# A change to a kernel

A Trainium2 kernel in raw Bass. Each change is traced through the code before it is run; then its result is given, and at the end why.

## The inputs

From the reference program:

~~~python
D_MODEL = 1024
BATCH = 1
SEQ = 128
DEPTH = 4
DEC_BATCH = 1
DEC_SEQ = 256
PAST_LEN = 128
GRID_W = 64
N_MIXERS = 3
N_ATTN_LAYERS = (DEPTH + 2) // 3
N_CONV_LAYERS = (DEPTH + 1) // 3
N_HGRN_LAYERS = DEPTH // 3
N_MOD = 9
N_NORMS = 6
D_FF = 2816
FFN_RES = 0.5
ATTN_HEADS = 16
ATTN_KV_HEADS = 4
ATTN_GROUPS = ATTN_HEADS // ATTN_KV_HEADS
HEAD_DIM = 64
ATTN_DIM = ATTN_HEADS * HEAD_DIM
WINDOW = 128
BLOCK = 128
ATTN_SCALE = HEAD_DIM ** -0.5
ROPE_BASE = 10000.0
ROPE_PAIRS_PER_AXIS = HEAD_DIM // 4
CONV_WIDTH = 3
HGRN_HEADS = 8
HGRN_DK = 128
HGRN_DV = D_MODEL // HGRN_HEADS
HGRN_FD = HGRN_HEADS * HGRN_DK
CHUNK = 16
EPS = 1e-6
kernel_name = 'hybrid_diffusion_prefix_trunk_step'
_drawn_inputs = setup_inputs
def setup_inputs(seed: int = 0) -> dict:
    key = jax.random.key(seed)
    ks = jax.random.split(key, 24)
    nrm = lambda k, shape, s: jax.random.normal(k, shape, jnp.float32) * s
    D = D_MODEL
    qkv_dim = ATTN_DIM + 2 * ATTN_KV_HEADS * HEAD_DIM
    return {
        'x_prompt': nrm(ks[0], (BATCH, SEQ, D), 1.0),
        'x_sample': nrm(ks[1], (DEC_BATCH, DEC_SEQ, D), 1.0),
        'cache_k': nrm(ks[2], (DEC_BATCH, N_ATTN_LAYERS, PAST_LEN, ATTN_KV_HEADS, HEAD_DIM), 1.0),
        'cache_v': nrm(ks[3], (DEC_BATCH, N_ATTN_LAYERS, PAST_LEN, ATTN_KV_HEADS, HEAD_DIM), 1.0),
        'state_hgrn': nrm(ks[4], (DEC_BATCH, N_HGRN_LAYERS, 2, HGRN_HEADS, HGRN_DK, HGRN_DV), 0.5),
        'c': nrm(ks[5], (DEC_BATCH, D), 1.0),
        'c_ctx': nrm(ks[6], (D,), 1.0),
        'w_ada': nrm(ks[7], (DEPTH, D, N_MOD * D), 0.5 * D ** -0.5),
        'b_ada': nrm(ks[8], (DEPTH, N_MOD * D), 0.01),
        'norm_g': 1.0 + nrm(ks[9], (DEPTH, N_NORMS, D), 0.05),
        'w_ffn_in': nrm(ks[10], (DEPTH, 2, D, 2 * D_FF), D ** -0.5),
        'w_ffn_out': nrm(ks[11], (DEPTH, 2, D_FF, D), D_FF ** -0.5),
        'w_attn_qkv': nrm(ks[12], (N_ATTN_LAYERS, D, qkv_dim), D ** -0.5),
        'w_attn_o': nrm(ks[13], (N_ATTN_LAYERS, ATTN_DIM, D), ATTN_DIM ** -0.5),
        'attn_sink': nrm(ks[14], (N_ATTN_LAYERS, ATTN_HEADS), 1.0),
        'w_conv_in': nrm(ks[15], (N_CONV_LAYERS, D, 3 * D), D ** -0.5),
        'conv_w': nrm(ks[16], (N_CONV_LAYERS, CONV_WIDTH, D), CONV_WIDTH ** -0.5),
        'conv_b': nrm(ks[17], (N_CONV_LAYERS, D), 0.01),
        'w_conv_out': nrm(ks[18], (N_CONV_LAYERS, D, D), D ** -0.5),
        'w_hgrn_in': nrm(ks[19], (N_HGRN_LAYERS, D, 3 * HGRN_FD + 2 * D), D ** -0.5),
        'hgrn_lb': nrm(ks[20], (2, DEPTH, HGRN_FD), 1.0),
        'hgrn_norm_g': 1.0 + nrm(ks[21], (N_HGRN_LAYERS, HGRN_DV), 0.05),
        'w_hgrn_out': nrm(ks[22], (N_HGRN_LAYERS, D, D), D ** -0.5),
    }
def setup_inputs(seed=0):
    import zlib
    import numpy as np
    out = dict(_drawn_inputs(seed))
    spreads = {}
    factors = {'state_hgrn': 8.0, 'attn_sink': 8.0, 'conv_b': 22.205, 'hgrn_norm_g': 17.066}
    for name, (base, spread) in spreads.items():
        noise = np.random.default_rng([zlib.crc32(name.encode()), seed]).standard_normal(out[name].shape)
        drawn = base * np.exp(spread * noise) if base else spread * noise
        out[name] = jnp.asarray(drawn.astype(out[name].dtype))
    for name, factor in factors.items():
        out[name] = (out[name] * factor).astype(out[name].dtype)
    return out
~~~

## The kernel

This version passes the check below. Parts that the changes do not touch are left out, as marked.

~~~python
from contextlib import ExitStack
import numpy as np
import concourse.bass as bass
from concourse import mybir
F32 = mybir.dt.float32
F32R = mybir.dt.float32r
I32 = mybir.dt.int32
ALU = mybir.AluOpType
ACT = mybir.ActivationFunctionType
AX_X = mybir.AxisListType.X
P = 128
D = 1024
DC = D // P
TP, TS = 128, 256
T = TP + TS
NT = T // P
# ... lines 17 to 29 left out
LEVELS = 7
CREDIT = 4
RAW, RING, H2 = 4, 6, 4
# ... lines 33 to 69 left out
    for lv in range(5):
# ... lines 71 to 81 left out
def build(nc, ins, outs, n_sub=12):
# ... lines 83 to 112 left out
    def hgrn_column(p):
        kind, head = hgrn_block(p)
        return HGRN_COLUMNS.index(kind) * D + head * P
    def mixer_blocks(s):
# ... lines 117 to 119 left out
        elif sub_kind[s] == "conv":
# ... lines 121 to 129 left out
    for s in range(N_SUB):
# ... lines 131 to 133 left out
        for ph in mine:
            ph.block0, ph.use0 = at, list(uses)
            at += 4 * ph.groups
            if ph.kind != "qkv":
                uses = [u + (ph.groups if ph.kind != "hgrn" else
                             sum(hgrn_bank(p) == j for p in range(4 * ph.groups))) for j, u in enumerate(uses)]
# ... lines 140 to 156 left out
        return {f + 1: u for f, u in sums_of(s).items()}
    def slabs_at(s, f):
        u0, u1 = units_of[s]
# ... lines 160 to 166 stand in the diff
                direct_units.append(u)
                continue
            for k in range(DC):
# ... lines 170 to 172 left out
    def ada_src(u, k):
        return W["w_ada"][u // N_MOD, k * P:(k + 1) * P, (u % N_MOD) * D:(u % N_MOD + 1) * D]
# ... lines 175 to 180 left out
    def place(name, shape, dt, offset=None):
        size = int(np.prod(shape[1:])) * 4
        size = (size + 31) // 32 * 32
        if offset is None:
# ... lines 185 to 200 left out
    h_hi = place("h_hi", [P, DC, T], F32R)
# ... lines 202 to 204 left out
    w_hi = place("w_hi", [P, RING, D], F32R)
    w_lo = place("w_lo", [P, RING, D], F32R)
# ... lines 207 to 246 left out
    psum = [psum_stack.enter_context(nc.psum_tensor(f"bank{n}", [P, 512], F32)) for n in range(8)]
# ... lines 248 to 251 left out
    w_hi_made, w_lo_made, block_done = sem("w_hi_made"), sem("w_lo_made"), sem("block_done")
# ... lines 253 to 255 left out
    ada_first_in = [sem(f"ada_first_in{n}") for n in range(2 * DC)]
    fold_made, sums_made = sem("fold_made"), sem("sums_made")
    ada_used, rows_copied, rows_made = sem("ada_used"), sem("rows_copied"), sem("rows_made")
    ada_turned, mods_made = sem("ada_turned"), sem("mods_made")
# ... lines 260 to 274 left out
    def need(eng, signal, n):
        if n > 0:
            eng.wait_ge(signal, n)
# ... lines 278 to 281 left out
    ada_first = [put(f"ada_first{n}", [P, D]) for n in range(2 * DC)]
# ... lines 283 to 335 left out
    LOW = 5
# ... lines 337 to 367 left out
    def evacuated(eng, s, p):
        bank = hgrn_bank(p)
        eng.wait_ge(bank_free[bank], phases[s][0].use0[bank] + hgrn_uses(p) + 2)
# ... lines 371 to 376 left out
    woven_made = per_slot("woven_made")
    k_init, v_turned, vt_copied = per_slot("k_init"), per_slot("v_turned"), per_slot("vt_copied")
    Q_STEPS, K_STEPS, T_STEPS, SCORE_STEPS = 2 + 2 * LEVELS + 2, 2 * LEVELS, LEVELS + 1, LEVELS + 1
    q_step, k_step, t_step, scr_done, merged = (
# ... lines 381 to 423 left out
    def pe_attn(pe, s, first_two, in_block, out_part, ada_half, ada_turn):
        mm = nc.tensor.matmul
        a, mi, b0 = attn_number(s), mixer_number(s), first_block[s]
# ... lines 427 to 453 left out
        def rotate(n):
# ... lines 455 to 462 left out
            mm(psum[rope_bank(n)][:, 0:TS], stat, qkv[:, src, TP:T], start=True, stop=True).then_inc(rope_rot, 1)
        def scores(j):
# ... lines 465 to 481 left out
            for x, half in enumerate(halves):
                mm(psum[2 * x][:, T:T + P], q[x][0], kd[half, g, 0:TP], start=True, stop=True).then_inc(score_done, 1)
# ... lines 484 to 518 left out
        def unit_half(u, half):
            def slab(n):
                pe.wait_ge(ada_first_in[half * (DC // 2) + n], 2 * 16)
# ... lines 522 to 524 left out
            else:
                pe.wait_ge(rows_copied, direct_units.index(u) + 1)
# ... lines 527 to 550 left out
        pe.wait_ge(mods_made, units_end[s])
# ... lines 552 to 580 left out
        a, mi, b0 = attn_number(s), mixer_number(s), first_block[s]
# ... lines 582 to 659 left out
        a, b0 = attn_number(s), first_block[s]
# ... lines 661 to 726 left out
    def gp_attn(gp, s):
        G = nc.gpsimd
        a, mi = attn_number(s), mixer_number(s)
        def cosine(n):
            kind, i = ROPE_ORDER[n]
            gp.wait_ge(rope_rot, ROPE * a + n + 1)
            if kind == "k":
                gp.wait_ge(k_dup_copied, KVH * a + i + 1)
            G.tensor_tensor(rope_dst(n), rope_dst(n), cos_t, ALU.mult).then_inc(rope_cos, 1)
        def low_part(c):
            gp.wait_ge(mix_hi_made, DC * mi + c + 1)
            G.tensor_tensor(o_lo[:, c, :], tmp[:, 2 + c % 2, :], o_hi[:, c, :].bitcast(F32),
                            ALU.subtract).then_inc(o_lo_made, 1)
        gp.wait_ge(attn_in, 16 * 5 * (a + 1))
# ... lines 741 to 786 left out
    def gp_mix(gp, ph, i):
        G = nc.gpsimd
        if ph.kind == "conv_g":
            for j in range(4):
                c = 4 * i + j
                gp.wait_ge(mix_hi_made, DC * mixer_number(ph.s) + c + 1)
# ... lines 793 to 810 left out
    def sp_hgrn_start(sp, s):
        sp.wait_ge(block_done, phases[s][0].block0 + 1)
        sp.dma_start(hg_mask[:, :, :].rearrange("p l q -> p (l q)"), ins["k_masks"]).then_inc(mask_in, 16)
        sp.wait_ge(mods_made, units_end[s])
# ... lines 815 to 832 left out
    def pe_hgrn(pe, s, first_two, in_block, out_part):
        mm = nc.tensor.matmul
        ph = phases[s][0]
        def diagonal(z, i):
# ... lines 837 to 839 left out
            for t in range(NT):
                for g in range(4):
                    rows = slice(t * P + 32 * g, t * P + 32 * g + 32)
                    for d in range(DIRS):
                        last = mm(psum[SCORE + z][32 * g:32 * g + 32, 32 * t:32 * t + 32], hg_kr[z][:, d, rows],
                                  hg_q[:, 2 * i + z, rows], start=(d == 0), stop=(d == 1), tile_position=(0, 32 * g))
            last.then_inc(scr_done[z], 1)
        def turn_v(z, i):
            evacuated(pe, s, SLOTS * i + 6 + z)
            need(pe, st_copied[z], i)
# ... lines 850 to 853 left out
        def level(z, i, lv):
            if lv < LOW:
                pe.wait_ge(woven_made[z], LOW * i + lv + 1)
            else:
                pe.wait_ge(k_step[z], K_STEPS * i + 2 * lv)
            pe.wait_ge(q_step[z], Q_STEPS * i + 2 + 2 * lv)
            if lv < LOW:
                b = 1 << lv
                if lv == 0:
                    pe.wait_ge(diag_copied[z], i + 1)
                need(pe, merged[z], LOW * i + lv)
                out = psum[SCORE + z][:, level_cols(lv)]
                for t in range(NT):
                    for g in range(4):
                        first = t * P + 32 * g
                        last = mm(out[32 * g:32 * g + 32, 32 * t:32 * t + 32], hg_m[z][:, first:first + 32],
                                  woven(hg_qp[z], first, 32, b), start=True, stop=True, tile_position=(0, 32 * g))
                last.then_inc(scr_done[z], 1)
                return
            b = 1 << lv
            need(pe, o_step[z], i)
            for t in range(NT):
                for n in range(P // b):
                    d = n % 2
                    m = n + 1 - 2 * d
                    last = mm(psum[OUT + z][n * b:(n + 1) * b, t * P + m * b:t * P + (m + 1) * b],
                              hg_kr[z][:, d, t * P + n * b:t * P + (n + 1) * b],
                              query(z, d)[:, t * P + m * b:t * P + (m + 1) * b],
                              start=True, stop=True, tile_position=(0, n * b))
            last.then_inc(scr_done[z], 1)
        def across(z, i):
            pe.wait_ge(k_step[z], K_STEPS * (i + 1))
            pe.wait_ge(q_step[z], Q_STEPS * i + 2 + 2 * LEVELS)
            pe.wait_ge(diag_copied[z], i + 1)
            pe.wait_ge(merged[z], LOW * (i + 1))
            for d in range(DIRS):
                mm(psum[SCORE + z][:, d * P:(d + 1) * P], hg_kr[z][:, d, (1 + d) * P:(2 + d) * P],
# ... lines 891 to 895 left out
        def end_state(z, i):
            pe.wait_ge(kt_copied[z], i + 1)
            vt = values_of(2 * i + z)
            for d in range(DIRS):
                last = mm(psum[BYTOKEN + z][:, d * P:(d + 1) * P], far_keys(2 * i + z)[:, d, :], vt[:, 0, :],
                          start=True, stop=True)
            last.then_inc(st_done[z], 1)
        def output(z, i):
# ... lines 904 to 908 left out
            mm(out[:, 0:P], vt[:, 0, :], sc[:, 0:P], start=True, stop=True)
            for d in range(DIRS):
                mm(out[:, P:T], hg_in[z][:, d, :], query(z, d)[:, P:T], start=(d == 0), stop=False,
                   skip_group_check=True)
            for t in range(1, NT):
                mm(out[:, t * P:(t + 1) * P], vt[:, t, :], sc[:, t * P:(t + 1) * P],
                   start=False, stop=False, skip_group_check=True)
                d = 2 - t
                last = mm(out[:, t * P:(t + 1) * P], vt[:, NT - t, :], x[:, d, :],
                          start=False, stop=True, skip_group_check=True)
            last.then_inc(o_done[z], 1)
        def norm_sums(z, i):
            pe.wait_ge(o_gated[z], i + 1)
            for t in range(NT):
                last = mm(psum[OUT + z][:, T + t:T + t + 1], hg_q[:, 2 * i + z, t * P:(t + 1) * P], ones[:, 0:1],
                          start=True, stop=True)
            last.then_inc(o_var[z], 1)
        def norm_spread(z, i):
            pe.wait_ge(o_dg_made[z], i + 1)
            mm(psum[OUT + z][:, 0:T], ones[:, :], hg_v[:, 2 * i + z, :], start=True, stop=True).then_inc(o_spread[z], 1)
        def step(i, k):
# ... lines 930 to 932 left out
            for z in range(2):
                if k < LEVELS:
                    level(z, i, k)
                elif k == LEVELS:
                    across(z, i)
                elif k == LEVELS + 1:
                    end_state(z, i)
            for z in range(2):
                if k == 0 and i > 0:
                    norm_sums(z, i - 1)
                elif k == 2 and i > 0:
                    norm_spread(z, i - 1)
                elif k == 3:
                    turn_v(z, i)
                elif k == LEVELS + 1:
                    output(z, i)
        for p in range(1, in_blocks[s]):
            if p == 1:
                first_two(s, (0, 1))
                pe.wait_ge(mods_made, units_end[s])
                continue
            bank = hgrn_bank(p)
            pe.wait_ge(bank_free[bank], ph.use0[bank] + hgrn_uses(p) + 1)
            in_block(ph.block0 + p, bank)
# ... lines 957 to 968 left out
        for c in range(DC - TAIL):
            out_part(c, (1, 2))
            for z in range(2):
                if c == 0:
                    norm_sums(z, last_pair)
                elif c == 1:
# ... lines 975 to 979 left out
    def act_hgrn(act, s, split):
# ... lines 981 to 983 left out
        act.wait_ge(mods_made, units_end[s])
        def evacuate(p):
            kind, h = hgrn_block(p)
            bank = hgrn_bank(p)
            act.wait_ge(block_done, ph.block0 + p + 1)
            if kind == "v":
                A(hg_v[:, h, :], psum[bank][:, 0:T], ACT.Copy).then_inc(bank_free[bank], 1)
            else:
                if p >= 2:
                    evacuated(act, s, p - 2)
                A(tmp[:, p % 2, :], psum[bank][:, 0:T], ACT.Sigmoid).then_inc(sig_made, 1)
        def keys(z, i):
            need(act, kr_turned[z], i)
# ... lines 997 to 1000 left out
        def weave(z, i, lv):
            if lv == 0:
# ... lines 1003 to 1008 stand in the diff
            act.wait_ge(scr_done[z], SCORE_STEPS * i + 1)
            need(act, s_copied[z], 5 * i)
# ... lines 1011 to 1015 left out
        def scores(z, i):
            sc = hg_q[:, 2 * i + z, :]
            act.wait_ge(scr_done[z], SCORE_STEPS * i + 1 + LEVELS)
            A(sc, psum[OUT + z][:, 0:T], ACT.Copy).then_inc(s_copied[z], 1)
            act.wait_ge(merged[z], LOW * (i + 1))
# ... lines 1021 to 1029 left out
        def end_state(z, i):
            act.wait_ge(st_done[z], i + 1)
            need(act, state_stored[z], 16 * i)
# ... lines 1033 to 1040 left out
        def step(i, k):
            for z in range(2):
                if k == 0:
                    diagonal(z, i)
                elif k == 3:
                    values(z, i)
                elif k == LEVELS - 1:
                    scores(z, i)
                elif k == LEVELS:
                    far(z, i)
                elif k == LEVELS + 1:
                    end_state(z, i)
                elif k == LEVELS + 2 and i + 1 < PAIRS:
                    keys(z, i + 1)
                    weave(z, i + 1, 0)
            for z in range(2):
                if k == LEVELS + 1 and i >= 0:
                    squares(z, i)
                elif k == 3 and i > 0:
                    high_part(z, i - 1)
        for p in range(in_blocks[s]):
# ... lines 1062 to 1066 left out
            split(ph.block0 + p + 6)
            i, k = slot_of(p)
            if i >= 0 and k < LOW - 1:
# ... lines 1070 to 1096 left out
    def dve_hgrn(dve, s, split):
# ... lines 1098 to 1100 left out
        def evacuate(p):
# ... lines 1102 to 1105 left out
            bank, sig, freed = psum[hgrn_bank(p)][:, 0:T], tmp[:, p % 2, :], bank_free[hgrn_bank(p)]
# ... lines 1107 to 1110 left out
            elif kind == "q":
                V.scalar_tensor_tensor(out=hg_q[:, h, :], in0=bank, scalar=P ** -0.5, in1=sig,
                                       op0=ALU.mult, op1=ALU.mult).then_inc(freed, 1)
            else:
                V.tensor_tensor(hg_g[:, h, :], bank, sig, ALU.mult).then_inc(freed, 1)
        def queries(z, i):
            need(dve, o_done[z], i)
# ... lines 1118 to 1121 left out
        def level(z, i, lv):
            h = 2 * i + z
            dve.wait_ge(scr_done[z], SCORE_STEPS * i + 2 + lv)
            dve.wait_ge(q_step[z], Q_STEPS * i + 2 + 2 * lv)
            if lv > 0:
                dve.wait_ge(t_step[z], T_STEPS * i + 1 + lv)
            for d in range(DIRS):
                part = halves(query(z, d), 1 << lv)[:, :, 1 - d]
                V.tensor_tensor(part, part, decay(z, d, h, lv, d), ALU.mult).then_inc(q_step[z], 1)
        def merge(z, i, lv):
            if lv == 0:
                dve.wait_ge(diag_copied[z], i + 1)
            need(dve, merged[z], LOW * i + lv)
# ... lines 1135 to 1137 left out
        def far(z, i):
            dve.wait_ge(kr_turned[z], i + 1)
            dve.wait_ge(t_step[z], T_STEPS * (i + 1))
# ... lines 1141 to 1166 left out
        def step(i, k):
# ... lines 1168 to 1170 left out
            for z in range(2):
                if k == 1 and i > 0:
                    norm_diagonal(z, i - 1)
                elif k == LEVELS:
                    far(z, i)
                elif k == LEVELS + 2 and i + 1 < PAIRS:
                    queries(z, i + 1)
            for z in range(2):
                if k < LEVELS:
                    level(z, i, k)
            for z in range(2):
                if k < LOW:
# ... lines 1183 to 1185 left out
                elif k == 2 and i > 0:
                    norm_output(z, i - 1)
        for p in range(in_blocks[s]):
# ... lines 1189 to 1197 left out
            split(ph.block0 + p + 6)
# ... lines 1199 to 1202 left out
            for z in range(2):
                make(z, last_pair)
    def gp_hgrn_core(gp, s):
# ... lines 1206 to 1218 stand in the diff
                                    ALU.mult).then_inc(t_step[z], 1)
            else:
                gp.wait_ge(t_step[z], T_STEPS * i + 1 + lv)
# ... lines 1222 to 1227 stand in the diff
        def norm_root(z, i):
            gp.wait_ge(var_read[z], i + 1)
            G.tensor_tensor(hg_r[z][:, 4:4 + NT], hg_r[z][:, 0:NT], m_half, ALU.pow).then_inc(root_made[z], 1)
        def low_part(z, i):
            h = 2 * i + z
            gp.wait_ge(mix_hi_made, DC * mi + h + 1)
            G.tensor_tensor(o_lo[:, h, :], tmp[:, 2 + z, :], o_hi[:, h, :].bitcast(F32),
                            ALU.subtract).then_inc(o_lo_made, 1)
        for i in range(PAIRS):
# ... lines 1237 to 1242 stand in the diff
                    elif lv == 3 and i > 0:
                        low_part(z, i - 1)
        for make in (norm_root, low_part):
# ... lines 1246 to 1263 left out
    def _(sp):
        def load_block(b):
            need(sp, w_lo_made, b - RAW + 1)
# ... lines 1267 to 1271 left out
        def load_ada(u, k):
# ... lines 1273 to 1276 left out
                sp.wait_ge(fold_made, 2 * (n - DC // 2 + 1))
            sp.dma_start(ada_raw[:, n % (DC // 2), :], ada_src(u, k)).then_inc(ada_landed[n % (DC // 2)], 16)
# ... lines 1279 to 1287 stand in the diff
            sp.dma_start(g_dram[s].rearrange("g c p -> p (g c)"), g_out[:, :, :].rearrange("p g c -> p (g c)"),
                         allow_slow_non_contiguous=True).then_inc(g_written, 16)
        def read_gains(s):
            sp.wait_ge(g_written, 16 * (s + 1))
            need(sp, og_made, 2 * NT * s)
            src = g_dram[s:s + 1].rearrange("s g c p -> s (g c p)").to_broadcast([P, 2 * D])
            sp.dma_start(g_rows[:, :, :].rearrange("p g d -> p (g d)"), src).then_inc(g_landed, 16)
        def sub_layer(s):
            b0 = first_block[s]
            slabs = {}
            if sub_kind[s] == "ffn":
                for f in range(FC):
                    for n, slab in enumerate(slabs_at(s, f)):
                        slabs.setdefault(at_a(f) + 3 + n, []).append(slab)
            for b in range(n_blocks(s)):
                if s > 0 or b >= 4:
                    load_block(b0 + b)
                for u, k in slabs.get(b, ()):
# ... lines 1306 to 1314 left out
                elif b == (3 if sub_kind[s] == "attn" else 12):
                    sp_core_start(sp, s)
                elif sub_kind[s] == "hgrn" and b % SLOTS == 4 and b > 2 * SLOTS:
# ... lines 1318 to 1326 left out
            if sub_kind[s] == "hgrn":
                for z in range(2):
                    sp.wait_ge(scr_done[z], SCORE_STEPS * (PAIRS - 1) + 1 + LOW)
            read_gains(s)
            if sub_kind[s] == "hgrn":
# ... lines 1332 to 1338 stand in the diff
                            (CB, 8, W["conv_b"].rearrange("l (r p) -> (l r) p", p=P)),
                            (CC, 8, W["c"].rearrange("b (r p) -> (b r) p", p=P)),
# ... lines 1341 to 1361 left out
    def _(pe):
        mm = nc.tensor.matmul
        def in_block(b, bank):
            pe.wait_ge(w_lo_made, b + 1)
            out = psum[bank][:, 0:T]
            for k in range(DC):
                wh = w_hi[:, b % RING, k * P:(k + 1) * P]
                wl = w_lo[:, b % RING, k * P:(k + 1) * P]
                mm(out, wh, h_hi[:, k, :], start=(k == 0), stop=False)
                mm(out, wh, h_lo[:, k, :], start=False, stop=False)
                last = mm(out, wl, h_hi[:, k, :], start=False, stop=(k == DC - 1))
            last.then_inc(block_done, 1)
        def first_blocks(s, banks):
            b0, n = first_block[s], 2 * NT * (s + 1)
            for pair in range(DC // 2):
                pe.wait_ge(h_low_made if pair < 2 else h_high_made, n - 1 + pair % 2)
                rest = slice(P, T)
                for j, bank in enumerate(banks):
                    if pair == 0:
                        pe.wait_ge(w_lo_made, b0 + j + 1)
                    for k in (2 * pair, 2 * pair + 1):
                        for w in (w_hi, w_lo):
                            mm(psum[bank][:, rest], w[:, (b0 + j) % RING, k * P:(k + 1) * P], h_hi[:, k, rest],
                               start=False, stop=False, skip_group_check=True)
            for half in (1, 0):
                pe.wait_ge(h_lo_made, (NT - 1) * (2 * (s + 1) - half))
                pe.wait_ge(h_lo_last, 2 * (s + 1) - half)
                for j, bank in enumerate(banks):
                    for k in range(4 * half, 4 * half + 4):
                        last = mm(psum[bank][:, 0:T], w_hi[:, (b0 + j) % RING, k * P:(k + 1) * P], h_lo[:, k, :],
                                  start=False, stop=(k == 3), skip_group_check=True)
                    if half == 0:
# ... lines 1394 to 1406 stand in the diff
            out = psum[2 * t + n][:, :]
            mm(out, hi[:, tokens(t)], w_hi[:, b % RING, columns(n)], start=opens, stop=False)
            mm(out, hi[:, tokens(t)], w_lo[:, b % RING, columns(n)], start=False, stop=False)
            return mm(out, lo[:, tokens(t)], w_hi[:, b % RING, columns(n)], start=False, stop=closes)
# ... lines 1411 to 1419 left out
        def out_block(s, c, b, tiles=range(NT)):
            pe.wait_ge(w_lo_made, b + 1)
# ... lines 1422 to 1435 left out
        def out_tail(s, chunks, b):
# ... lines 1437 to 1439 left out
            for t in range(NT):
                for n, i in late_last if t == 0 else order:
                    if t == 0 and n == 0:
                        pe.wait_ge(w_lo_made, b + i + 1)
# ... lines 1444 to 1448 left out
                    elif i == TAIL - 1:
# ... lines 1450 to 1452 left out
            if e < N_SUB:
                turn_normed(e, 1)
                if sub_kind[s] == "ffn":
                    pe.wait_ge(a_read, FC * (ffn_number(s) + 1))
                    pe.wait_ge(b_read, FC * (ffn_number(s) + 1))
                    need(pe, mods_made, units_end[s])
# ... lines 1459 to 1462 left out
        def ada_half(half, bank, slab):
            for n in range(DC // 2):
                k = (half % 2) * (DC // 2) + n
                for q in range(4):
                    last = mm(psum[bank][32 * q:32 * q + 32, 0:ADA_COLS], cond[:, k, :],
# ... lines 1468 to 1470 left out
        def fold_columns(u, bank):
            pe.wait_ge(sums_made, sum_number[u])
            need(pe, mods_made, u)
            parts = fold_sums[:, :, :].rearrange("p g (c r) -> p r c g", r=4)
            for r in range(4):
                out = psum[bank][32 * r:32 * r + 32, T:T + 2 * DC].rearrange("p (c g) -> p c g", g=2)
                last = mm(out, quad, parts[:, r], start=True, stop=True, tile_position=(0, 32 * r))
            last.then_inc(ada_turned, 1)
        def ada_turn(u, bank):
            pe.wait_ge(rows_made, direct_units.index(u) + 1)
            for c in range(2):
                out = psum[bank][:, 0:16].rearrange("p (q c g) -> p c q g", c=2, g=2)[:, c]
                last = mm(out, ada_rows[:, c * P:(c + 1) * P], sel, start=True, stop=True)
            last.then_inc(ada_turned, 1)
# ... lines 1485 to 1490 left out
        def ffn(s):
            b0, n0 = first_block[s], FC * ffn_number(s)
            folds = folds_of(s)
            for f in range(FC):
# ... lines 1495 to 1506 left out
                if f in folds and f < FC - 1:
                    pe.wait_ge(mods_made, folds[f] + 1)
            out_tail(s, range(FC - TAIL, FC), b0 + at_o(FC - TAIL))
        def mixer(s):
# ... lines 1511 to 1517 left out
            if sub_kind[s] == "attn":
                pe_attn(pe, s, first_blocks, in_block, out_part, ada_half, ada_turn)
# ... lines 1520 to 1523 left out
            for p in range(n_in):
                if p == 1:
                    first_blocks(s, (0, 1))
                elif p > 1:
# ... lines 1528 to 1534 left out
        def turn(n, source, rows):
            bank = n % 4
            if n >= 4:
                pe.wait_ge(turn_copied_v if n % 2 == 0 else turn_copied_a, (n - 4) // 2 + 1)
            nc.tensor.transpose(psum[bank][:, 0:rows], source, base_k[0:rows, 0:rows]).then_inc(turn_done, 1)
        pe.wait_ge(consts_in, 16)
        pe.wait_ge(vec_in, 16 * 11)
        for n, rows in enumerate(VEC_ROWS):
            turn(n, vin[0:rows, n, :], rows)
        pe.wait_ge(turn_copied_v, 3)
        pe.wait_ge(turn_copied_a, 3)
        pe.wait_ge(cond_made, 3)
        for half in range(4):
# ... lines 1548 to 1554 stand in the diff
                pe.wait_ge(rows_made, half // 2)
            def slab(n, half=half):
                pe.wait_ge(ada_first_in[4 * half + n], 16)
# ... lines 1558 to 1564 stand in the diff
        pe.wait_ge(mods_made, 2)
        first_tile(0)
        for s in range(N_SUB):
# ... lines 1568 to 1572 left out
    def _(act):
        A = nc.scalar.activation
        def split(b):
            if b >= len(blocks):
                return
            act.wait_ge(raw_landed[b % RAW], 16 * (b // RAW + 1))
            need(act, block_done, b - RING + 1)
            A(w_hi[:, b % RING, :], raw[:, b % RAW, :], ACT.Copy).then_inc(w_hi_made, 1)
# ... lines 1581 to 1587 stand in the diff
            split_to = 6
            for f in range(FC):
                for b in range(split_to, at_a(f) + 6):
                    split(b0 + b)
                split_to = max(split_to, at_a(f) + 6)
                act.wait_ge(block_done, b0 + at_a(f) + 1)
                need(act, b_read, n0 + f - 1)
                A(tmp[:, f % 2, :], psum[6][:, 0:T], ACT.Silu).then_inc(a_read, 1)
                split(b0 + split_to)
                split_to += 1
            for b in range(split_to, n_blocks(s) + 2):
                split(b0 + b)
        def mixer(s):
            b0, n_in = first_block[s], in_blocks[s]
            if sub_kind[s] == "attn":
                load_table(ACT.Exp)
                act_attn(act, s, split, ada_copy)
            for ph in phases[s]:
                if ph.kind == "hgrn":
                    act_hgrn(act, s, split)
                if ph.kind in ("hgrn", "qkv"):
                    continue
                for i in range(ph.groups):
                    for half in range(2):
                        act_mix(act, ph, i, half)
                        p = ph.block0 - b0 + 4 * i + 2 * half
                        split(b0 + p + 6)
                        split(b0 + p + 7)
            for c in range(6, DC - TAIL + 6):
                split(b0 + n_in + c)
# ... lines 1618 to 1627 left out
        def y_squares(e, t):
            for n in range(2):
# ... lines 1630 to 1634 left out
                need(act, squares_made, number - 2)
                A(junk[number % 3], y[:, t, columns(n)], ACT.Square, scale=1.0 / 32,
                  accum_out=y_ss[:, 2 * t + n:2 * t + n + 1]).then_inc(squares_made, 1)
        def modulate(e, t, half):
            act.wait_ge(hn_turned, 2 * (NT * e + t) + half + 1)
            act.wait_ge(s_ready, e + 1)
            if t == NT - 1 and half == 0:
                act.wait_ge(h_low_made, 2 * NT * (e + 1))
            g = group_of(t)
            for k in range(4 * half, 4 * half + 4):
                last = A(hf[:, t, k, :], psum[2 * t + half][:, k % 4 * P:(k % 4 + 1) * P], ACT.Identity,
                         bias=mod[:, 3 * e * DC + k, g:g + 1], scale=s_cols[:, k, g:g + 1])
# ... lines 1647 to 1649 left out
        def boundary(e):
# ... lines 1651 to 1656 left out
            elif e > 0:
# ... lines 1658 to 1668 left out
                y_squares(e, 2)
                modulate(e, 1, 1)
                modulate(e, 2, 1)
# ... lines 1672 to 1681 stand in the diff
                modulate(e, 2, 1)
                modulate(e, 2, 0)
            if e < N_SUB:
                for b in range(2, 6):
                    split(first_block[e] + b)
# ... lines 1687 to 1691 left out
        for n, (src, r0, nr) in enumerate(((bias_rows, 0, 128), (bias_rows, 128, 128), (bias_rows, 256, 32),
# ... lines 1693 to 1708 left out
    def _(dve):
        V = nc.vector
        def split(b):
            if b >= len(blocks):
                return
            dve.wait_ge(w_hi_made, b + 1)
            V.tensor_tensor(w_lo[:, b % RING, :], raw[:, b % RAW, :], w_hi[:, b % RING, :].bitcast(F32),
                            ALU.subtract).then_inc(w_lo_made, 1)
        def round_first(b):
            dve.wait_ge(raw_landed[b % RAW], 16 * (b // RAW + 1))
            V.tensor_copy(w_hi[:, b % RING, :], raw[:, b % RAW, :]).then_inc(w_hi_made, 1)
        def ada_add(half, bank):
            u = half // 2
            dve.wait_ge(ada_used, 2 * direct_units.index(u) + 2)
            dve.wait_ge(rows_copied, direct_units.index(u) + 1)
            V.tensor_tensor(ada_rows[:, :], psum[bank][:, 0:ADA_COLS], ada_rows[:, :], ALU.add).then_inc(rows_made, 1)
        def fold_slab(u, k):
            n = slab_number[u, k]
            dve.wait_ge(ada_landed[n % (DC // 2)], 16 * (n // (DC // 2) + 1))
            if k == 0:
                need(dve, sums_made, sum_number[u] - 1)
# ... lines 1730 to 1737 left out
        def fold_sum(u):
            dve.wait_ge(fold_made, fold_number[u, DC - 1])
            need(dve, ada_turned, u)
# ... lines 1741 to 1747 stand in the diff
        def ffn(s):
            b0, n0 = first_block[s], FC * ffn_number(s)
            sums, folds = sums_of(s), folds_of(s)
            split_to = 6
            for f in range(FC):
                if f > 0:
                    for b in range(split_to, at_a(f) + 7):
                        split(b0 + b)
# ... lines 1756 to 1758 left out
                need(dve, h2_lo_made, n0 + f - 1)
# ... lines 1760 to 1770 left out
            for b in range(split_to, n_blocks(s) + 2):
                split(b0 + b)
        def mixer(s):
            b0, n_in = first_block[s], in_blocks[s]
            for ph in phases[s]:
                if ph.kind == "hgrn":
                    dve_hgrn(dve, s, split)
                elif ph.kind == "qkv":
                    dve_attn(dve, s, split, ada_add, mod_add)
                if ph.kind in ("hgrn", "qkv"):
                    continue
                for i in range(ph.groups):
                    for half in range(2):
                        dve_mix(dve, ph, i, half)
                        p = ph.block0 - b0 + 4 * i + 2 * half
                        split(b0 + p + 6)
                        split(b0 + p + 7)
            for c in range(6, DC - TAIL + 6):
                split(b0 + n_in + c)
# ... lines 1790 to 1811 left out
        def normed(e, t):
            dve.wait_ge(y_r_made, NT * e + t + 1)
            need(dve, y_made, 2 * (NT * (e - 1) + t) + 2 if e > 0 else 0)
            need(dve, hn_turned, 2 * (NT * e + t) - 2)
# ... lines 1816 to 1818 left out
        def hi_of(e, t, half):
            dve.wait_ge(hf_high if half else hf_low, NT * e + t + 1)
            ks = slice(4 * half, 4 * half + 4)
            V.tensor_copy(h_hi[:, ks, tokens(t)], hf[:, t, ks, :]).then_inc(h_high_made if half else h_low_made, 2)
        def hi_last(e, half):
            t, g = NT - 1, group_of(NT - 1)
            dve.wait_ge(hn_turned, 2 * (NT * e + t) + half + 1)
            dve.wait_ge(s_ready, e + 1)
            if half == 1:
                dve.wait_ge(hf_high, NT * e + t + 1)
            for k in range(4 * half, 4 * half + 4):
                last = V.tensor_scalar(h_hi[:, k, tokens(t)], psum[2 * t + half][:, k % 4 * P:(k % 4 + 1) * P],
                                       s_cols[:, k, g:g + 1], mod[:, 3 * e * DC + k, g:g + 1], ALU.mult, ALU.add)
                if k % 2 == 1:
                    last.then_inc(h_high_made if half else h_low_made, 1)
        def lo_last(e, half):
# ... lines 1835 to 1837 left out
            V.tensor_tensor(h_lo[:, ks, tokens(t)], hf[:, t, ks, :], h_hi[:, ks, tokens(t)].bitcast(F32),
                            ALU.subtract).then_inc(h_lo_last, 1)
        def boundary(e):
            if e == 0:
                for t in range(NT):
# ... lines 1843 to 1857 stand in the diff
                lo_last(e, 0)
            elif e < N_SUB:
# ... lines 1860 to 1869 left out
                hi_of(e, 0, 0)
# ... lines 1871 to 1873 left out
                hi_of(e, 0, 1)
# ... lines 1875 to 1877 left out
                hi_of(e, 1, 0)
                y_variance(e, 2)
                normed(e, 2)
                hi_of(e, 1, 1)
# ... lines 1882 to 1891 left out
            if e < N_SUB:
                for b in range(2, 6):
                    split(first_block[e] + b)
# ... lines 1895 to 1913 left out
    @blk.gpsimd
    def _(gp):
# ... lines 1916 to 1922 stand in the diff
            n = cols_n[0] = cols_n[0] + 1
            G.tensor_tensor(s_cols[:, :, :], mod[:, mod_cols(3 * s + 1), :], g, ALU.mult).then_inc(cols_step, 1)
            gp.wait_ge(cols_step, n)
            G.tensor_tensor(s_cols[:, :, :], s_cols[:, :, :], g, ALU.add).then_inc(s_ready, 1)
        def out_gains(s):
            gp.wait_ge(mods_made, 3 * s + 3)
            need(gp, g_written, 16 * s)
# ... lines 1930 to 1936 left out
            gp.wait_ge(cols_step, n)
# ... lines 1938 to 1942 left out
        def out_root(e, t):
            gp.wait_ge(o_var_made, NT * (e - 1) + t + 1)
            G.tensor_tensor(o_r[:, t:t + 1], o_var_t[:, t:t + 1], m_half[:, 0:1], ALU.pow).then_inc(o_r_made, 1)
        def y_root(e, t):
            gp.wait_ge(y_var_made, NT * e + t + 1)
            G.tensor_tensor(y_r[:, t:t + 1], y_var_t[:, t:t + 1], m_half[:, 0:1], ALU.pow).then_inc(y_r_made, 1)
        def lo_half(e, t, half):
            gp.wait_ge(h_high_made if half else h_low_made, 2 * (NT * e + t) + 2)
            ks = slice(4 * half, 4 * half + 4)
            G.tensor_tensor(h_lo[:, ks, tokens(t)], hf[:, t, ks, :], h_hi[:, ks, tokens(t)].bitcast(F32),
                            ALU.subtract).then_inc(h_lo_made, 1)
        def boundary(e):
# ... lines 1955 to 1961 left out
            elif e < N_SUB:
# ... lines 1963 to 1965 left out
                gp.wait_ge(h_high_made, 2 * (NT * e + NT - 2) + 2)
# ... lines 1967 to 1972 left out
        def ffn(s):
            n0 = FC * ffn_number(s)
            for f in range(FC):
                if f == FC - TAIL:
                    gains(s)
                gp.wait_ge(h2_hi_made, n0 + f + 1)
                G.tensor_tensor(h2_lo[:, f % H2, :], tmp[:, 2 + f % 2, :], h2_hi[:, f % H2, :].bitcast(F32),
                                ALU.subtract).then_inc(h2_lo_made, 1)
        def mixer(s):
            for ph in phases[s]:
                if ph.kind == "conv_g":
                    gains(s)
                for i in range(ph.groups):
                    gp_mix(gp, ph, i)
            if sub_kind[s] == "hgrn":
                gains(s)
            elif sub_kind[s] == "attn":
                out_gains(s)
            gp_core(gp, s)
            if sub_kind[s] == "attn":
                scale_gains(s + 1)
        gp.sem_inc(o_lo_made, CREDIT)
        gp.wait_ge(turn_copied_a, 2)
        gp.wait_ge(turn_copied_v, 3)
        gp.wait_ge(consts_set, 2)
# ... lines 1998 to 2024 left out
~~~

## The check

Each version is built for the chip and then run in the instruction-level simulator with its race detector on. The run must end, and the outputs must be finite and agree with the reference within bounds. A version can fail by a data race, a semaphore race, a deadlock, NaN or inf, wrong values, a read of memory that it has not written, or a refusal by the build. The simulator fills memory that was never written with NaN and refuses most reads of bytes that still belong to an earlier tile. The race detector takes semaphore waits and drains, with what follows from them, as order. Queue order serves between TensorE's matmuls and transposes, except in the row-tile case below; on another engine it does not order a compute instruction's write after an earlier compute instruction's read, whatever the distance. It also counts as data races, when nothing orders them, two engines on one PSUM bank and 32-partition quadrant, reads included; two matmuls from different row tiles of one tiling mode into one bank and quadrant; and two Pool instructions in which different Q7 cores both read or both write the same 16 partitions, the cores being counted from each operand's start partition. A wait on an engine's compute instruction covers its earlier compute instructions. Most reads of SBUF or PSUM bytes last written under another tensor's name are refused, padding included.

## Change 1, to the kernel above

~~~diff
--- before.py
+++ after.py
@@ -160,7 +160,9 @@
         u = u0 + f // FOLD_F
         return [(u, 2 * (f % FOLD_F) + n) for n in range(2)] if u < u1 else []
     slab_number, fold_number, sum_number = {}, {}, {}
-    direct_units = [0, 1]
+    direct_units = [1, 0]
+    def turned_ahead(u):
+        return direct_units.index(u) if u < 2 else u
     for s in range(N_SUB):
         for u in range(*units_of[s]):
             if sub_kind[s] != "ffn":
@@ -1003,6 +1005,7 @@
                 act.wait_ge(k_init[z], 2 * i + 2)
                 need(act, scr_done[z], SCORE_STEPS * (i - 1) + 1 + LOW if i > 0 else 0)
             else:
+                act.wait_ge(scr_done[z], SCORE_STEPS * i + 1 + lv)
                 act.wait_ge(k_step[z], K_STEPS * i + 2 * lv)
             A(hg_m[z][:, :], woven(hg_kr[z], 0, T, 1 << lv), ACT.Copy).then_inc(woven_made[z], 1)
         def diagonal(z, i):
@@ -1206,13 +1209,11 @@
         G = nc.gpsimd
         mi = mixer_number(s)
         gp.wait_ge(mods_made, units_end[s])
-        def level(z, i, lv):
+        def decays(z, i, lv):
             h = 2 * i + z
             if lv == 0:
                 need(gp, q_step[z], Q_STEPS * i)
-            gp.wait_ge(scr_done[z], SCORE_STEPS * i + 2 + lv)
-            need(gp, k_step[z], K_STEPS * i + 2 * lv)
-            if lv == 0:
+                gp.wait_ge(scr_done[z], SCORE_STEPS * i + 1)
                 for d in range(DIRS):
                     f = hg_f[d][:, h, :].rearrange("p (n two) -> p n two", two=2)
                     G.tensor_tensor(hg_t[z][:, d, 0:DECAYS[1]], f[:, :, 0], f[:, :, 1],
@@ -1222,6 +1223,16 @@
                 t = hg_t[z][:, :, DECAYS[lv - 1]:DECAYS[lv]].rearrange("p d (n two) -> p d n two", two=2)
                 G.tensor_tensor(hg_t[z][:, :, DECAYS[lv]:DECAYS[lv + 1]], t[:, :, :, 0], t[:, :, :, 1],
                                 ALU.mult).then_inc(t_step[z], 1)
+        def level(z, i, lv):
+            h = 2 * i + z
+            if lv < LOW:
+                gp.wait_ge(scr_done[z], SCORE_STEPS * i + 1)
+                gp.wait_ge(woven_made[z], LOW * i + lv + 1)
+            else:
+                gp.wait_ge(scr_done[z], SCORE_STEPS * i + 2 + lv)
+            need(gp, k_step[z], K_STEPS * i + 2 * lv)
+            if lv > 0:
+                gp.wait_ge(t_step[z], T_STEPS * i + 1 + lv)
             for d in range(DIRS):
                 part = halves(hg_kr[z][:, d, :], 1 << lv)[:, :, d]
                 G.tensor_tensor(part, part, decay(z, d, h, lv, 1 - d), ALU.mult).then_inc(k_step[z], 1)
@@ -1237,6 +1248,8 @@
             for lv in range(LEVELS):
                 for z in range(2):
                     level(z, i, lv)
+                for z in range(2):
+                    decays(z, i, lv)
                 for z in range(2):
                     if lv == 0 and i > 0:
                         norm_root(z, i - 1)
@@ -1279,9 +1292,9 @@
         def load_unit(s, u, b):
             if b == 6:
                 sp.wait_ge(block_done, first_block[s])
-            elif b == 12:
+            elif b == 9:
                 sp.wait_ge(ada_used, 2 * direct_units.index(u) + 1)
-            for k in {3: (0, 1, 2), 6: (3, 4, 5), 12: (6, 7)}.get(b, ()):
+            for k in {3: (0, 1, 2), 6: (3, 4, 5), 9: (6, 7)}.get(b, ()):
                 sp.dma_start(unit_slab[k][:, :], ada_src(u, k)).then_inc(ada_first_in[k], 16)
         def write_gains(s):
             sp.wait_ge(g_ready, s + 1)
@@ -1332,7 +1345,7 @@
                 sp_core(sp, s)
         def first_slabs(ns):
             for n in ns:
-                sp.dma_start(ada_first[n][:, :], ada_src(n // DC, n % DC)).then_inc(ada_first_in[n], 16)
+                sp.dma_start(ada_first[n][:, :], ada_src(direct_units[n // DC], n % DC)).then_inc(ada_first_in[n], 16)
         first_slabs(range(3))
         sp.dma_start(base_k[:, :], ins["k_base"]).then_inc(consts_in, 16)
         for r0, nr, src in ((CW, 24, W["conv_w"].rearrange("l j (r p) -> (l j r) p", p=P)),
@@ -1394,13 +1407,15 @@
                         last.then_inc(block_done, 1)
         def first_tile(s):
             b0 = first_block[s]
-            for k in range(DC):
+            places = [(k, j) for k in range(DC) for j in range(2)]
+            if s == 0:
+                places = [(k, j) for j in range(2) for k in range(DC)]
+            for k, j in places:
                 pe.wait_ge(h_low_made if k < 4 else h_high_made, 2 * NT * s + 2)
-                for j, bank in enumerate(first_banks(s)):
-                    pe.wait_ge(w_lo_made, b0 + j + 1)
-                    for w in (w_hi, w_lo):
-                        mm(psum[bank][:, 0:P], w[:, (b0 + j) % RING, k * P:(k + 1) * P], h_hi[:, k, 0:P],
-                           start=(k == 0 and w is w_hi), stop=False, skip_group_check=True)
+                pe.wait_ge(w_lo_made, b0 + j + 1)
+                for w in (w_hi, w_lo):
+                    mm(psum[first_banks(s)[j]][:, 0:P], w[:, (b0 + j) % RING, k * P:(k + 1) * P], h_hi[:, k, 0:P],
+                       start=(k == 0 and w is w_hi), stop=False, skip_group_check=True)
         def first_banks(s):
             return (6, 7) if sub_kind[s] == "ffn" else (0, 1)
         def out_half(b, t, n, hi, lo, opens, closes):
@@ -1548,7 +1563,7 @@
             if half == 2:
                 for t in range(NT):
                     turn_normed(0, t)
-                ada_turn(0, 7)
+                ada_turn(1, 7)
             if half % 2 == 1:
                 pe.wait_ge(rows_copied, half // 2 + 1)
             elif half > 0:
@@ -1558,7 +1573,7 @@
                 return ada_first[4 * half + n]
             ada_half(half, 6, slab)
         pe.wait_ge(mods_made, 1)
-        ada_turn(1, 7)
+        ada_turn(0, 7)
         pe.wait_ge(consts_set, 1)
         for _ in range(UNREAD):
             mm(psum[6][:, 0:P], ident, ones[:, :], start=True, stop=True)
@@ -1581,7 +1596,7 @@
         def ada_copy(half, bank):
             u = half // 2
             act.wait_ge(ada_used, 2 * direct_units.index(u) + 1)
-            need(act, ada_turned, u)
+            need(act, ada_turned, turned_ahead(u))
             A(ada_rows[:, :], psum[bank][:, 0:ADA_COLS], ACT.Copy).then_inc(rows_copied, 1)
         def ffn(s):
             b0, n0 = first_block[s], FC * ffn_number(s)
@@ -1672,10 +1687,10 @@
                 modulate(e, 2, 0)
             else:
                 y_squares(e, 0)
-                ada_copy(0, 6)
+                ada_copy(2, 6)
                 y_squares(e, 1)
                 y_squares(e, 2)
-                ada_copy(2, 6)
+                ada_copy(0, 6)
                 for t in range(NT - 1):
                     modulate(e, t, 0)
                     modulate(e, t, 1)
@@ -1741,7 +1756,7 @@
             V.tensor_reduce(fold_sums[:, :, :], fold[:, :, :].rearrange("p g (b i) -> p g b i", i=32), AX_X, ALU.add,
                             apply_transpose=True).then_inc(sums_made, 1)
         def mod_add(u, bank, at=0):
-            dve.wait_ge(ada_turned, u + 1)
+            dve.wait_ge(ada_turned, turned_ahead(u) + 1)
             bias = b_cols[:, mod_cols(u)].unsqueeze(2).to_broadcast([P, DC, 2])
             V.tensor_tensor(mod[:, mod_cols(u), :], psum[bank][:, at:at + 2 * DC].rearrange("p (c g) -> p c g", g=2),
                             bias, ALU.add).then_inc(mods_made, 1)
@@ -1843,15 +1858,17 @@
                     y_variance(e, t)
                 for t in range(NT):
                     normed(e, t)
-                for u in range(2):
+                for u in (1, 0):
                     ada_add(2 * u + 1, 6)
                     mod_add(u, 7)
-                for b in range(2):
-                    round_first(b)
-                    split(b)
-                for t in range(NT - 1):
-                    hi_of(e, t, 0)
-                    hi_of(e, t, 1)
+                round_first(0)
+                split(0)
+                hi_of(e, 0, 0)
+                round_first(1)
+                hi_of(e, 0, 1)
+                split(1)
+                hi_of(e, 1, 0)
+                hi_of(e, 1, 1)
                 hi_last(e, 0)
                 hi_last(e, 1)
                 lo_last(e, 1)
@@ -1916,7 +1933,7 @@
         G = nc.gpsimd
         cols_n = [0]
         def scale_gains(s):
-            gp.wait_ge(mods_made, 3 * s + 2)
+            gp.wait_ge(mods_made, 3 * s + 2 if s > 0 else 1)
             for signal, n in ((h_low_made, 2 * NT * s), (h_high_made, 2 * NT * s), (hf_low, NT * s), (hf_high, NT * s)):
                 need(gp, signal, n)
             g = g_cols[:, norm_col(s, 0):norm_col(s, 0) + DC].unsqueeze(2).to_broadcast([P, DC, 2])
~~~

### Trace

1. Hunks in order.
- `direct_units = [1, 0]` and `turned_ahead(u)`: unit order at start-up.
- `weave`, `lv > 0`: added wait on `scr_done[z]`, value `SCORE_STEPS * i + 1 + lv`.
- Pool `level` split into `decays` (writes `hg_t`, increments `t_step`) and `level` (writes `hg_kr`, increments `k_step`). The waits move, and both `decays` calls follow both `level` calls.
- `load_unit`: slabs 6 and 7 move from b = 12 to b = 9.
- `first_slabs`: the source goes through `direct_units`.
- `first_tile`: for s = 0 the loop runs block by block, banks 0/1 or 6/7.
- `ada_turn` order 1 then 0, bank 7. `ada_copy` order 2 then 0, with `turned_ahead`. `mod_add` waits with `turned_ahead`.
- DVE `boundary(0)`: units (1, 0), and splits interleaved with `hi_of`.
- `scale_gains`: for s = 0 it waits for `mods_made` 1 instead of 2.

2. Start-up counts. `direct_units.index(1)` is 0 and `index(0)` is 1. Slabs 0..7 come from unit 1 and 8..15 from unit 0. PE halves 0 and 1 use slabs 0..7, so they compute unit 1. ACT `ada_copy(2, 6)` has u = 1 and waits for `ada_used` 1 and no turn, then takes `rows_copied` to 1. DVE `ada_add(3, 6)` waits for `ada_used` 2 and `rows_copied` 1, giving `rows_made` 1. PE `ada_turn(1, 7)` waits for `rows_made` 1 and takes `ada_turned` to 1. `mod_add(1, 7)` waits for `turned_ahead(1) + 1` = 1, giving `mods_made` 1. For unit 0, `ada_copy(0, 6)` waits for `ada_used` 3 and `ada_turned` 1; `ada_add(1, 6)` waits for 4 and 2; `ada_turn(0, 7)` waits for `rows_made` 2, after `pe.wait_ge(mods_made, 1)` frees bank 7; `mod_add(0, 7)` waits for `ada_turned` 2. The counts agree, and the chain does not stop.

3. Later units: `turned_ahead(u)` returns u for u >= 2, the old value. `direct_units.append(u)` places them from index 2, unchanged.

4. `weave` against `hg_m`. Can ACT overwrite `hg_m` while PE reads it? `SCORE_STEPS` is 8. PE level lv - 1 raises `scr_done` to 8i + 2 + (lv - 1) = 8i + 1 + lv, the value of the new wait. For i = 0, lv = 1 it is 2; for i = 3, lv = 4 it is 29. The removed implication through `k_step` is replaced.

5. Pool `level` against readers of `hg_kr`. For lv < 5, PE `level` reads `hg_m`, not `hg_kr`. For lv < 5 within a pair, the `hg_kr` readers seen are the diagonal, covered by `scr_done` 8i + 1, and `weave`, covered by `woven_made` 5i + lv + 1. For lv = 5 and 6, PE reads `hg_kr` directly and the Pool waits for 8i + 7 and 8i + 8, those matmuls' increments. Closed.

6. `decays` counts. At lv = 0 two increments take `t_step` to 8i + 2; lv >= 1 waits for 8i + 1 + lv and leaves 8i + 2 + lv, ending at 8i + 8 for lv = 6. `level` lv waits for 8i + 1 + lv, left by `decays` lv - 1, which is earlier in Pool order. Overwriting `hg_t` for the next pair: DVE readers are covered by `need(gp, q_step[z], Q_STEPS * i)`. Pool readers are covered because `level(z, i, 0)` has already waited for `k_step` 14i. `level` 0 no longer waits for `q_step`, but it does not write `hg_t`. No cycle: `weave` lv + 1 needs Pool level lv and PE level lv, and neither needs `weave` lv + 1. The writers of `hg_f` are left out; `keys` and the diagonal's waits are also left out, and no fault is claimed there.

7. `load_unit` at b = 9. The slabs wait for `ada_used` 2 * index + 1, the first half's use, as before; only the place in SP order moves. The PE position that raises it lies in a left-out part, so the printed lines do not show a cycle.

8. `first_tile(0)`. Each bank gets its `start=True` once, at k = 0 with `w_hi`: j = 0, k = 0 for the first bank and j = 1, k = 0 for the second. Banks differ, so the clearing of bits over a whole 2 KiB bank, which the Trainium skill's PSUM page describes, touches no other group. `w_lo_made` waits are b0 + 1 and b0 + 2, both supplied. In DVE, `hi_of(0, 0)` precedes the second split; ACT's production of `hf` for tiles 0 and 1 does not depend on that split. Closed.

9. `scale_gains(0)` now waits for `mods_made` 1. It reads `mod[:, mod_cols(3 * s + 1), :]`, unit 1, which the first `mod_add` wrote. Its own operand is ready. It then raises `s_ready` to 1.

10. What else did `s_ready` carry? ACT `modulate(e, t, half)` waits for `hn_turned` and `s_ready` (and `h_low_made` only for the last tile), then uses `bias=mod[:, 3 * e * DC + k, g:g + 1]`. For e = 0 and k = 0..7 this is columns 0..7, unit 0. Formerly `s_ready` 1 implied `mods_made` 2, hence both units. Now it implies only unit 1. Is unit 0 ordered another way?
- `hn_turned` comes from `turn_normed(0, t)`, issued at half 2, before the unit 0 matmuls.
- ACT's preceding call is `ada_copy(0, 6)`, which waits for `ada_used` 3 and `ada_turned` 1. Its output `rows_copied` 2 is an input to unit 0's remaining chain: half 3, `ada_add(1, 6)`, `ada_turn(0, 7)`, `mod_add(0, 7)`.
- The next printed ACT lines are `for t in range(NT - 1): modulate(e, t, 0)`. No `mods_made` wait stands there.
So ACT may read `mod[:, 0]` while or before DVE writes it. In time the read even leads: `s_ready` needs two small Pool operations after unit 1, while unit 0 still needs half 3's four slabs, an add, a turn and another add.

11. The Trainium skill's Vector engine page says a same-engine read after a write is not made safe by the DRAIN. `hi_of` waits on `hf_low` and `hf_high`, from the ACT instructions of step 10, which themselves carry no order after `mod_add(0, 7)`. Lines 1955 to 1961 of the Pool's boundary are left out; the printed `scale_gains` itself carries only the count 1.

12. Weighing. The weave, decay and turn orders hold. It is present on every schedule as an unordered pair. A NaN from columns not yet written could accompany it, but the missing order is the primary fault. The forecast is a data race on `mod` between ACT `modulate(0, 0, 0)` and DVE `mod_add(0, 7)`.

Verdict before the run: it fails with a data race (chance of passing: 8 in 100).

### Result

The version read memory that it had not written, or went out of bounds.

~~~text
RuntimeError: Attempt to read data for sbuf tensor mod_70 (id: 27) accessed memory that's uninitialized
~~~

## Trying a fix

Step 10 found this fault: the unwritten `mod_70` bytes are unit 0's columns of `mod`, read by `modulate` once `scale_gains(0)` waits only for `mods_made` 1. The readers need count 2 themselves; waiting there keeps the early `scale_gains(0)`. Step 11's `hi_last` gets the same wait.

~~~diff
--- before.py
+++ after.py
@@ -1692,4 +1692,5 @@
                 y_squares(e, 2)
                 ada_copy(0, 6)
+                act.wait_ge(mods_made, 2)
                 for t in range(NT - 1):
                     modulate(e, t, 0)
@@ -1868,4 +1869,5 @@
                 hi_of(e, 0, 1)
                 split(1)
+                dve.wait_ge(mods_made, 2)
                 hi_of(e, 1, 0)
                 hi_of(e, 1, 1)
~~~

Both `mod_add` calls precede every DVE step that depends on `modulate`, and the ACT wait follows `ada_copy(0, 6)`, the last ACT input to unit 0, so count 2 arrives without a cycle. Every bias column is then written before ACT or DVE reads it. The remaining risk is a second fault that the early stop hid, in the `hg_kr` and `hg_m` waits or the load at b = 9, where some lines are left out. Chance of passing: 80 in 100.

The patched version passed the check.

The run confirms that asking for `mods_made` 2 before the first `modulate` cures the fault; the patched version was not run on a chip. The early `scale_gains(0)` stays. Every `modulate` at e = 0 reads unit 0's columns, so the ACT wait gives up no overlap that was correct. The DVE wait is likely implied through `hf_low` and `hf_high`, whose increments stand in left-out lines, so this run does not show it to be needed. The load at b = 9 passed, but was not tested alone.

## Why change 1 failed

The rule that decides the case comes from the code: a wait covers only the increments that its count requires and what is ordered before them. Before the change `scale_gains(0)` waited for `mods_made` 2, so `s_ready` 1 carried both units to every waiter, although the Pool engine itself reads only unit 1's columns.

A chip could be harmed: engines are ordered only by semaphores, so an early ACT read would add whatever bytes lay in SBUF as bias. Not run.

The trace in hindsight. Steps 9 and 10 reached the cause; step 12 chose the wrong outcome. Step 10 had written "In time the read even leads", and step 12 then relegated the unwritten columns to "A NaN from columns not yet written could accompany it" and ranked the missing order first.

What was assumed is that an unordered pair is always reported as a race. The printed lines show no earlier write to `mod` columns 0 to 7 at e = 0. They also show that unit 0's remaining chain (half 3, an add, a turn, another add) is much longer than the two Pool operations before `s_ready`. The check refuses most reads of bytes never written, this one among them, so with the read running first that is the first failure.

The counts of steps 2, 4 and 6 hold: `ada_turned` 1 then 2, `scr_done` 8i + 1 + lv in `weave`, and `t_step` 8i + 2 to 8i + 8. Step 7 left the load at b = 9 open; the patched version keeps it and ends without a deadlock. `s_ready` no longer covers `hi_last` either, but `hi_last` is queued after `mod_add(0, 7)`, so it is the less likely reader in the message.

To carry over. When a start-up order is changed and a shared ready signal is raised after fewer units, list every operand its waiters read, not only what its producer reads. If the late operand has no earlier write and its remaining chain is clearly longer than the signal's, expect an uninitialised read before a reported race.
